# A change to a kernel

A Trainium2 kernel in Tile. Each change is traced through the code before it is run; then its result is given, and at the end why.

## The inputs

From the reference program:

~~~python
D_MODEL = 1024
BATCH = 1
SEQ = 1024
DEPTH = 2
N_MIXERS = 3
EXPAND = 2
D_INNER = EXPAND * D_MODEL
GLA_HEADS = 4
GLA_DK = D_MODEL // GLA_HEADS
GLA_DV = D_INNER // GLA_HEADS
GLA_RANK = 16
GLA_GATE_NORM = 16.0
GLA_CHUNK = 64
DSA_HEADS = 16
DSA_HEAD_DIM = D_INNER // DSA_HEADS
IDX_HEADS = 8
IDX_DIM = 64
TOPK_MAX = 256
Q_BLOCK = 128
ATTN_SCALE = DSA_HEAD_DIM ** -0.5
INDEX_SCALE = (IDX_HEADS ** -0.5) * (IDX_DIM ** -0.5)
CONV_WIDTH = 31
ROPE_THETA = 500000.0
DSA_ROT_DIM = DSA_HEAD_DIM // 4
IDX_ROT_DIM = IDX_DIM // 4
PLE_DIM = 256
ALPHA = (2 * DEPTH) ** 0.25
BETA = (8 * DEPTH) ** -0.25
NORM_EPS = 1e-5
GLA_IN = 2 * GLA_HEADS * GLA_DK + 2 * D_INNER + GLA_RANK
DSA_IN = 2 * D_INNER + 2 * DSA_HEAD_DIM + IDX_HEADS * IDX_DIM + IDX_DIM + IDX_HEADS
CONV_IN = 3 * D_INNER
kernel_name = 'hybrid_gla_dsa_conformer_deepnorm'
_drawn_inputs = setup_inputs
def setup_inputs(seed: int = 0) -> dict:
    key = jax.random.key(seed)
    ks = jax.random.split(key, 24)
    n_gla = len(range(0, DEPTH, N_MIXERS))
    n_dsa = len(range(1, DEPTH, N_MIXERS))
    n_conv = len(range(2, DEPTH, N_MIXERS))
    def normal(k, shape, scale):
        return jax.random.normal(k, shape, jnp.float32) * scale
    x = normal(ks[0], (BATCH, SEQ, D_MODEL), 1.0)
    p = normal(ks[1], (DEPTH, BATCH, SEQ, PLE_DIM), 1.0)
    offsets = jax.random.randint(ks[2], (BATCH, 1), 0, 1024, dtype=jnp.int32)
    positions = offsets + jnp.arange(SEQ, dtype=jnp.int32)[None, :]
    return {
        'x': x,
        'p': p,
        'positions': positions,
        'gla_w_in': normal(ks[3], (n_gla, D_MODEL, GLA_IN), D_MODEL ** -0.5),
        'gla_w_a2': normal(ks[4], (n_gla, GLA_RANK, GLA_HEADS * GLA_DK), GLA_RANK ** -0.5),
        'gla_b_a': normal(ks[5], (n_gla, GLA_HEADS * GLA_DK), 0.1),
        'gla_gn_g': 1.0 + normal(ks[6], (n_gla, D_INNER), 0.02),
        'gla_w_out': normal(ks[7], (n_gla, D_INNER, D_MODEL), BETA * D_INNER ** -0.5),
        'dsa_w_in': normal(ks[8], (n_dsa, D_MODEL, DSA_IN), D_MODEL ** -0.5),
        'dsa_w_out': normal(ks[9], (n_dsa, D_INNER, D_MODEL), BETA * D_INNER ** -0.5),
        'conv_w_in': normal(ks[10], (n_conv, D_MODEL, CONV_IN), D_MODEL ** -0.5),
        'conv_dw_w': normal(ks[11], (n_conv, CONV_WIDTH, D_INNER), CONV_WIDTH ** -0.5),
        'conv_dw_b': normal(ks[12], (n_conv, D_INNER), 0.02),
        'conv_ln_g': 1.0 + normal(ks[13], (n_conv, D_INNER), 0.02),
        'conv_ln_b': normal(ks[14], (n_conv, D_INNER), 0.02),
        'conv_w_out': normal(ks[15], (n_conv, D_INNER, D_MODEL), BETA * D_INNER ** -0.5),
        'ln_g': 1.0 + normal(ks[16], (DEPTH, D_MODEL), 0.02),
        'ln_b': normal(ks[17], (DEPTH, D_MODEL), 0.02),
        'ple_w': normal(ks[18], (DEPTH, PLE_DIM, D_MODEL), 0.5 * PLE_DIM ** -0.5),
        'ple_gate_w': normal(ks[19], (DEPTH, D_MODEL, D_MODEL), D_MODEL ** -0.5),
    }
def setup_inputs(seed=0):
    import zlib
    import numpy as np
    out = dict(_drawn_inputs(seed))
    spreads = {}
    factors = {'gla_w_a2': 2.724, 'gla_b_a': 6.041, 'gla_gn_g': 8.0}
    for name, (base, spread) in spreads.items():
        noise = np.random.default_rng([zlib.crc32(name.encode()), seed]).standard_normal(out[name].shape)
        drawn = base * np.exp(spread * noise) if base else spread * noise
        out[name] = __import__('jax').numpy.asarray(drawn.astype(out[name].dtype))
    for name, factor in factors.items():
        out[name] = (out[name] * factor).astype(out[name].dtype)
    return out
~~~

## The kernel

This version passes the check below. Parts that the changes do not touch are left out, as marked.

~~~python
import heapq
import math
from contextlib import ExitStack
from itertools import cycle
import concourse.bass as bass
import concourse.tile as tile
from concourse import mybir
from concourse._compat import with_exitstack
F32 = mybir.dt.float32
F32R = mybir.dt.float32r
BF16 = mybir.dt.bfloat16
F16 = mybir.dt.float16
# ... lines 13 to 15 left out
OP = mybir.AluOpType
PSUM = bass.MemoryType.PSUM
D = 1024
L = 1024
NH = 2
HT = 512
NK = 8
GH = 4
# ... lines 24 to 40 left out
class Flow:
    def __init__(self, nc):
        self.pe = nc.tensor
        self.now, self.n, self.heap, self.pacers = 0.0, 0, [], []
    def mm(self, out, lhsT, rhs, start, stop):
        n = out.shape[-1] if len(out.shape) == 2 else math.prod(out.shape[1:])
        slow = lhsT.dtype != BF16 and (lhsT.dtype == F32 or n < 256)
        self.pe.matmul(out, lhsT, rhs, start=start, stop=stop)
        self.now += n * (4 if slow else 1) / 2400.0
    def transpose(self, out, in_, ident):
        self.pe.transpose(out, in_, ident)
        self.now += 0.109
    def at(self, t, fn):
        heapq.heappush(self.heap, (t, self.n, fn))
        self.n += 1
    def after(self, dt, fn):
        self.at(self.now + dt, fn)
    def chain(self, *steps):
        (_, first), rest = steps[0], steps[1:]
        first()
        if rest:
            self.after(rest[0][0], lambda: self.chain((0, rest[0][1]), *rest[1:]))
    def req(self, *have):
        if not all(have):
            raise NotReady
    def ordered(self, steps):
        count = [0]
        def wrap(i, f):
            def g():
                self.req(count[0] == i)
                f()
                count[0] += 1
            return g
        return [wrap(i, f) for i, f in enumerate(steps)]
    def one(self, late):
        t, _, fn = heapq.heappop(self.heap)
# ... lines 77 to 92 left out
    def need(self, have):
        late = []
        while not have():
            if self.one(late):
                self.put_back(late)
                late = []
        self.put_back(late)
# ... lines 100 to 106 left out
    def run(self, *gens):
        for g in gens:
            for _ in g:
                self.pace()
class Weights:
    def __init__(self, nc, pool, seq):
        self.nc, self.pool, self.seq = nc, pool, seq
        self.nd = self.ns = self.nu = self.part = 0
        self.due = 0.0
        self.staged, self.parts = {}, {}
# ... lines 117 to 119 left out
    def step(self):
# ... lines 121 to 123 left out
        if i == 0:
            self.loads(n + 1)
            self.parts[n] = tuple(self.pool.tile([128, 1024], F32R, tag=t, name=t, bufs=4) for t in ("whi", "wlo"))
        st = self.staged[n]
        hi, lo = self.parts[n]
# ... lines 129 to 141 left out
            st = self.pool.tile([128, 1024], F32, tag="wst", name="wst", bufs=2)
# ... lines 143 to 151 left out
class Background:
# ... lines 153 to 156 left out
    def pace(self, now):
        if self.gen is not None and now >= self.due:
            self.due = max(self.due, now - 2.0) + self.gap
# ... lines 160 to 169 left out
def trunk_kernel(ctx, tc, x_tok, x_T, p_T, pos, freq, g_q, g_k, g_v, g_z, g_a, g_a2, g_ba, g_gn, g_o,
                 d_q, d_k, d_v, d_z, d_qi, d_ki, d_o, ln_gb, ple_c, gate_c, out):
    nc = tc.nc
    act, dve, pool = nc.scalar, nc.vector, nc.gpsimd
    fl = Flow(nc)
    mm, after, chain = fl.mm, fl.after, fl.chain
    cp = ctx.enter_context(tc.tile_pool(name="cp", bufs=1))
    wp = ctx.enter_context(tc.tile_pool(name="wp", bufs=1))
    xp = ctx.enter_context(tc.tile_pool(name="xp", bufs=1))
    dp = ctx.enter_context(tc.tile_pool(name="dp", bufs=1, space=bass.MemoryType.DRAM))
    ctx.enter_context(tc.manual_schedule())
    def open_pool(stack, name, **kw):
        return stack.enter_context(tc.tile_pool(name=name, bufs=1, reuse_waits="tile", **kw))
    layer0 = ExitStack()
    lp = open_pool(layer0, "lp")
    pp = open_pool(layer0, "pp", space=PSUM)
    seq = []
    def out_keys(w, g):
        return [(("o", g, ch, c), w[g, ch, c]) for ch in range(2) for c in range(2)]
# ... lines 189 to 196 left out
    for half in range(NH):
        for h in range(GH):
            seq += [(("v", h, c), g_v[h, c]) for c in range(4)]
            if h == 0:
                seq += z_keys(0)
            seq += [(("q", 2 * h + d), g_q[2 * h + d]) for d in range(2)]
            seq += [(("k", 2 * h + d), g_k[2 * h + d]) for d in range(2)]
            seq += out_keys(g_o, h - 1) if h else []
            if h < GH - 1:
                seq += z_keys(h + 1)
# ... lines 207 to 229 stand in the diff
    fl.pacers += [W.pace, bg.pace]
    negs = cp.tile([128, 128], F32, name="negs")
    iota = negs.bitcast(I32)
    pool.iota(iota, pattern=[[1, 128]], base=0, channel_multiplier=-1)
    ident = cp.tile([128, 128], F32, name="ident")
    dve.tensor_scalar(ident, iota, 0.0, None, op0=OP.is_equal)
    cmask = cp.tile([128, 128], U8, name="cmask")
    dve.tensor_scalar(cmask, iota, 0.0, None, op0=OP.is_ge)
# ... lines 238 to 245 stand in the diff
    pool.iota(kflip, pattern=[[128, 8]], base=-254, channel_multiplier=1, allow_small_or_imprecise_dtypes=True)
    ba = cp.tile([128, 8], F32, name="ba")
    gn = cp.tile([128, 16], F32, name="gn")
    lngb = cp.tile([128, 2, 2, 8], F32, name="lngb")
    fq = cp.tile([128, 4], F32, name="fq")
    Afs = []
    for i in range(2):
        t = lp.tile([128, 128], F32, name=f"Af{i}")
        pool.memset(t, 0.0)
        Afs.append(t)
    wa2f = lp.tile([128, 256], F32, name="wa2f")
# ... lines 257 to 263 stand in the diff
    rope_s = dp.tile([4, 128, L], F32, name="rope_s")
    kv_s = dp.tile([6, 128, HT], F32, name="kv_s")
    sc_s = dp.tile([3, 128, L], F32, name="sc_s")
    psum = [pp, 3]
    def pbank():
        return psum[0].tile([128, 512], F32, tag="pb", name="pb", bufs=psum[1])
    def lo_part(lo, src, hi):
        dve.tensor_sub(lo, src, hi.bitcast(F32))
    def split(hi, lo, src, done=None):
        def second():
            lo_part(lo, src, hi)
            if done:
# ... lines 276 to 282 stand in the diff
        def put(self, k, src, alloc=None):
            xh, xl = alloc(k) if alloc else (x_tile(), x_tile())
            def done():
                self.t[k] = xh, xl
            split(xh, xl, src, done)
        def __getitem__(self, k):
            fl.need(lambda: self.t[k] is not None)
            return self.t[k]
    def fm_block(key, X, evac):
        hi, lo = W.take(key)
        ps = pbank()
        n = 0
        for k in range(NK):
            xh, xl = X[k]
            ks = slice(k * 128, k * 128 + 128)
            for l, r in ((hi, xh), (hi, xl), (lo, xh)):
                mm(ps, l[:, ks], r, n == 0, n == 23)
# ... lines 300 to 304 left out
    def narrow(w, n, t):
        st = wp.tile([128, NK, 16], F32, tag="wsm", name="wsm")
# ... lines 307 to 309 left out
        def fill():
            act.activation(t8[:, :, 0:n], st[:, :, :n], AF.Copy)
# ... lines 312 to 314 left out
    def narrow_mm(X, w8):
        ps = pbank()
        i = 0
        for k in range(NK):
            for r in X[k]:
                mm(ps, w8[:, k, :], r, i == 0, i == 15)
# ... lines 321 to 332 left out
    def a_phase(X, wah):
        ps = narrow_mm(X, wah)
        A = t2k("ah", F32R, 4)
# ... lines 336 to 361 left out
            def f():
                act.activation(ta[:, d], ta[:, d], AF.Exp, scale=-1.0)
                act.activation(ta[:, d], ta[:, d], AF.Ln, bias=1.0)
            return f
        def scan(d):
            def f():
                for c in range(4):
                    cs = slice(c * 128, c * 128 + 128)
                    dve.tensor_tensor_scan(m[:, d, cs], m[:, d, cs], ta[:, d, cs], 0.0,
                                           op0=OP.add, op1=OP.subtract)
# ... lines 372 to 392 left out
    def v_phase(u, X):
        h = u["h"]
        banks = [pbank(), pbank()] + [pp.tile([128, 512], F32, tag="U", name="U", bufs=2) for _ in range(2)]
        for c in range(4):
            hi, lo = W.take(("v", h, c))
            for t in range(4):
                ts = slice(t * 128, t * 128 + 128)
                for kk in range(2):
                    xh, xl = X[2 * c + kk]
                    ws = slice(kk * 512, kk * 512 + 512)
                    first, last = c == 0 and kk == 0, c == 3 and kk == 1
# ... lines 404 to 407 left out
                if c == 3:
                    vh, vl = t2k("v", F32R), t2k("v", F32R)
                    def done(vh=vh, vl=vl, t=t):
                        u["v"][t] = vh, vl
                    split(vh, vl, banks[t], done)
    def qk_phase(u, X):
        h = u["h"]
        qh = lp.tile([128, 2, HT], F32R, tag="qh", name="qh")
        ql = lp.tile([128, 2, HT], F32R, tag="ql", name="ql")
        def ev_q(d):
            def f(ps):
                fl.need(lambda: "q" in u)
                q = u["q"][:, d]
                def done():
                    if d:
                        u["qhl"] = qh, ql
                chain((0, lambda: dve.scalar_tensor_tensor(q, ps, 1.0 / 16.0, q, op0=OP.mult, op1=OP.mult)),
                      (0.9, lambda: split(qh[:, d], ql[:, d], q, done)))
            return f
        def ev_k(d):
            def f(ps):
                dve.tensor_mul(u["k"][:, d], ps, u["k"][:, d])
# ... lines 430 to 434 left out
    def z_phase(u, X):
        h = u["h"]
        zt = lp.tile([128, 4, HT], F32, tag="z", name="z", bufs=2)
        for b in range(4):
            def ev(ps, b=b):
# ... lines 440 to 446 left out
    def core_steps(u):
        h, half = u["h"], u["half"]
        fl.need(lambda: "qhl" in u and "D" in u)
        q, k, Dt, v = u["q"], u["k"], u["D"], u["v"]
        qh, ql = u["qhl"]
        u["ss"] = cp.tile([128, 4], F32, tag="ss", name="ss", bufs=2)
        u["rs"] = cp.tile([128, 4], F32, tag="rs", name="rs", bufs=2)
        st = {}
# ... lines 455 to 458 left out
        def make_S(c):
            parts = [[lp.tile([128, 512], F32R, tag=f"S{n}{d}", name="S") for n in "hl"] for d in range(2)]
# ... lines 461 to 463 left out
                def f():
                    dve.scalar_tensor_tensor(parts[d][1], R[h][:, d], Dt[:, d, c:c + 1], parts[d][0].bitcast(F32),
                                             op0=OP.mult, op1=OP.subtract)
                    if d:
                        st["S", c] = parts
                        st["made", c] = True
                return f
            chain((0, high(0)), (0.6, high(1)), (0.5, low(0)), (0.6, low(1)))
        def s1(c):
            def f():
# ... lines 474 to 476 left out
                tr = pp.tile([128, 3, 128], F32, tag="tr", name="tr")
# ... lines 478 to 502 left out
            def f():
                if not makes_state(c):
                    return
                fl.req(("kt", c) in st, v[c] is not None, not has_state(c) or ("made", c) in st)
                kh, kl = st.pop(("kt", c))
                vh, vl = v[c]
                for d in range(2):
                    ps = pp.tile([128, 512], F32, tag="U", name="U", bufs=2)
                    mm(ps, kh[:, d], vh, True, False)
                    mm(ps, kh[:, d], vl, False, False)
                    mm(ps, kl[:, d], vh, False, True)
                    if has_state(c):
                        dve.scalar_tensor_tensor(R[h][:, d], R[h][:, d], Dt[:, d, c:c + 1], ps,
                                                 op0=OP.mult, op1=OP.add)
                    else:
                        dve.tensor_copy(R[h][:, d], ps)
            return f
        def s3(c):
            def f():
                cs = slice(c * 128, c * 128 + 128)
                fl.req(("A", c) in st, v[c] is not None, not has_state(c) or ("S", c) in st)
                Ah, Al = st.pop(("A", c))
                vh, vl = v[c]
                ps = pp.tile([128, 512], F32, tag="o", name="o")
                ops = [(Ah, vh), (Al, vh), (Ah, vl)]
                if has_state(c):
                    for d, (sh, sl) in enumerate(st.pop(("S", c))):
                        ops += [(qh[:, d, cs], sh), (ql[:, d, cs], sh), (qh[:, d, cs], sl)]
                for i, (l, r) in enumerate(ops):
                    mm(ps, l, r, i == 0, i == len(ops) - 1)
                ot = lp.tile([128, 512], F32, tag="ot", name="ot", bufs=2)
                dve.tensor_copy(ot, ps)
                junk = lp.tile([128, 512], BF16, tag="junk", name="junk")
                act.activation(junk, ps, AF.Square, accum_out=u["ss"][:, c:c + 1])
                st["o", c] = ot
                u["late"] = c == 3
                if c < 3:
                    after(0.3, lambda: make_S(c + 1))
            return f
        def s4(c):
            def f():
                cs = slice(c * 128, c * 128 + 128)
                fl.req(("o", c) in st, "z" in u, h == 0 or u["prev"].get("out", 0) > c)
                ot = st.pop(("o", c))
                ps = pp.tile([128, 4, 128], F32, tag="oT", name="oT")
                for b in range(4):
                    fl.transpose(ps[:, b], ot[:, b * 128:b * 128 + 128], ident)
                uf = lp.tile([128, 4, 128], F32, tag="uf", name="uf", bufs=2)
                uh, ul = t2k("u", F32R), t2k("u", F32R)
                def done():
                    rc = slice(c, c + 1)
                    pool.tensor_scalar(u["rs"][:, rc], u["ss"][:, rc], 1.0 / 512.0, EPS, op0=OP.mult, op1=OP.add)
                    pool.tensor_tensor(u["rs"][:, rc], u["rs"][:, rc], mhalf[:, rc], op=OP.pow)
                    u["u"][c] = uh, ul
                chain((0, lambda: dve.tensor_mul(uf, ps, u["z"][:, :, cs])),
                      (0.8, lambda: split(uh, ul, uf.rearrange("p b t -> p (b t)"), done)))
# ... lines 559 to 561 left out
    def accumulate(parts, U, y, ch, rs=None, norm=None):
        nb = 2 * len(parts)
        for t in range(4):
            ps = pbank()
            n = 0
            for b in range(nb):
                uh, ul = U(t, b)
# ... lines 569 to 583 left out
    def out_phase(u, y, norm=None):
# ... lines 585 to 587 left out
        for ch in range(2):
# ... lines 589 to 593 left out
    def load_p(layer, half, alloc):
        P = []
        for k in range(2):
            st = xp.tile([128, HT], F32, tag="xst", name="xst", bufs=2)
            nc.sync.dma_start(st, p_T[layer, k, :, half * HT:half * HT + HT])
            ph, pl = alloc(), alloc()
            after(3.0, lambda ph=ph, pl=pl, st=st: split(ph, pl, st))
            P.append((ph, pl))
        return P
# ... lines 603 to 611 left out
            def stats():
                for c in range(2):
                    dve.bn_stats(st8[:, t, c], y[:, t, c * 512:c * 512 + 512])
                dve.bn_aggr(mv[:, t], st8[:, t])
                power()
# ... lines 617 to 622 left out
    def tail(layer, Pt, y, y_done, final, tp, xps, x_alloc, tmp, turned=None):
        ple = [tp.tile([128, 4, HT], F32, tag="z", name="ple", bufs=2) for _ in range(2)]
        X1 = [None] * NK
        X = XT()
# ... lines 627 to 635 left out
        for c in range(2):
            hi, lo = W.take(("p", layer, c))
            for b in range(4):
                ps = pbank()
                n = 0
                for k in range(2):
                    ph, pl = Pt[k]
# ... lines 643 to 660 left out
        for b in range(NK):
            def ev(ps, b=b):
                sg = tmp()
                def gated():
                    dve.tensor_mul(sg, sg, ple[b // 4][:, b % 4])
                    dve.tensor_add(X1[b], X1[b], sg)
# ... lines 667 to 700 left out
    def rope(x, c, s, swap, tmp, then):
        ab = []
        def first():
# ... lines 704 to 708 left out
        def second():
            dve.tensor_add(x, *ab)
        chain((0, lambda: None), (0.8, first), (1.6, second), (0.7, then))
    def small_head(half, X, f32t, alloc, qalloc, tmp, spsum, kih, kil, res):
# ... lines 713 to 730 left out
        def weights():
            pt = spsum()
# ... lines 733 to 751 left out
    def small_kv(half, X, f32t, alloc, tmp, spsum, kh, kl, vh, vl, res):
        hs = slice(half * HT, half * HT + HT)
        ch, sh = alloc(F32), alloc(F32)
# ... lines 755 to 757 left out
        def ev_k(ps):
            def done():
                res["k"] = True
# ... lines 761 to 763 left out
        def ev_v(ps):
            def turn():
                pt = spsum()
                for t in range(4):
                    fl.transpose(pt[:, t * 128:t * 128 + 128], vf[:, t * 128:t * 128 + 128], ident)
                def done():
                    res["v"] = True
# ... lines 771 to 784 left out
            def f():
                fl.req(res["q"][i] is not None, "w" in res, "ki" in res)
                e2 = max(e, 256)
                ps = ipsum()
                q = res["q"][i][:, t * 128:t * 128 + 128]
                mm(ps[:, :e2], q, kih[:, a:a + e2], True, False)
                mm(ps[:, :e2], q, kil[:, a:a + e2], False, True)
                r = rtile()
                w = res["w"][:, t, i:i + 1]
                d = sc[:, a:a + e]
                def add():
                    if i == 0:
                        dve.tensor_scalar(d, r[:, :e], w, None, op0=OP.mult)
                    else:
                        dve.scalar_tensor_tensor(d, r[:, :e], w, d, op0=OP.mult, op1=OP.add)
                    if i == 7 and a + e == n:
                        dve.copy_predicated(sc[:, n - 128:], fmask, negs)
                chain((0, lambda: act.activation(r[:, :e], ps[:, :e], AF.Relu)), (0.8, add))
            return f
        return fl.ordered([step(i, a, e) for i in range(8) for a, e in cuts(n)])
    def topk_steps(Ts, scs, sp, junk, tmp, on_act=()):
# ... lines 806 to 864 left out
        for j in range(nt):
# ... lines 866 to 870 left out
            dve.tensor_scalar(rem[:, j:j + 1], cnt[:, j:j + 1], -1.0, float(TOPK), op0=OP.mult, op1=OP.add)
# ... lines 872 to 877 left out
            dve.scalar_tensor_tensor(c, c, rem[:, j:j + 1], e, op0=OP.is_le, op1=OP.mult)
# ... lines 879 to 881 left out
            dve.tensor_scalar(bias_t[Ts[j]], c, -1.0, HIDE, op0=OP.add, op1=OP.mult)
            yield
    def causal_bias(T):
        n = 128 * T
        if n:
            pool.memset(bias_t[T][:, :n], 0.0)
        dve.tensor_scalar(bias_t[T][:, n:n + 128], fmask, -HIDE, None, op0=OP.mult)
    def spread(steps, start, length):
        for i, f in enumerate(steps):
            fl.at(start + length * (i + 0.5) / len(steps), f)
    B = 512 * 24 / 2400.0
    ups = lambda: pp.tile([128, 512], F32, tag="U", name="U", bufs=2)
    def start_half(half):
        X = XT()
        units = [{"half": half, "h": h, "last": half == NH - 1, "v": [None] * 4, "u": [None] * 4} for h in range(GH)]
        X.y = xp.tile([128, 4, D], F32, tag="y", name="y")
# ... lines 898 to 901 left out
        def feed():
# ... lines 903 to 907 left out
                load(k, 2)
            if half == 0:
                nc.sync.dma_start(ba, g_ba)
                nc.sync.dma_start(gn, g_gn)
                nc.sync.dma_start(lngb, ln_gb)
                nc.sync.dma_start(fq, freq)
            for k in range(NK):
                X.put(k, raw[:, k])
                yield
                if k == 2:
                    wah = narrow(g_a, 16, lp.tile([128, 1024], F32R, tag="e2", name="wah"))
                    g_load(0)
            g_split(units[0])
            units[0]["wah"] = wah()
            yield
        return X, units, feed()
    def feed_by(feeder, start, gap):
        due = [start]
        def feed_more(now):
            if now >= due[0]:
                due[0] = now + gap
# ... lines 929 to 932 left out
        fl.pacers.append(feed_more)
    for half in range(NH):
        hs = slice(half * HT, half * HT + HT)
        if half == 0:
            X, units, feeder = start_half(0)
# ... lines 938 to 941 left out
        else:
            X, units, feeder = nxt
        y = X.y
        def load_y(y=y, half=half):
            nc.sync.dma_start(y, x_tok[half * HT:(half + 1) * HT, :].rearrange("(t p) d -> p t d", p=128))
            for t in range(4):
                pool.tensor_scalar(y[:, t], y[:, t], ALPHA, 0.0, op0=OP.mult, op1=OP.add)
        if half == 0:
            for T in range(2):
                causal_bias(T)
        for h, u in enumerate(units):
            if h == 0:
                fl.run(v_phase(u, X))
                for _ in feeder:
# ... lines 956 to 959 left out
                def first_z():
                    zp = z_phase(u, X)
                    for i, _ in enumerate(zp):
# ... lines 963 to 974 left out
            bulk, n = [], 0
# ... lines 976 to 987 left out
            if h == GH - 1:
                Pt = load_p(0, half, lambda: t2k("ah", F32R, 4))
            else:
                fl.need(lambda: u.get("late"))
        norm, y_done = norm_steps(y, lp)
# ... lines 993 to 995 left out
        def gate_x(k):
            if k < 4:
                return t2k("u", F32R), t2k("u", F32R)
            if k < 6:
                return tuple(lp.tile([128, 512], F32R, tag=f"S{n}{k - 4}", name="S") for n in "hl")
            if k == 6:
                gate_x.q = [lp.tile([128, 2, HT], F32R, tag=t, name=t) for t in ("qh", "ql")]
            return tuple(t[:, k - 6] for t in gate_x.q)
        X = XT()
        def final(b, t, X=X, hs=hs):
            nc.sync.dma_start(x2s[b, :, hs], t)
            X.put(b, t)
        fl.run(tail(0, Pt, y, y_done, final, lp, ups, gate_x,
                    lambda: lp.tile([128, HT], F32, tag="uf", name="sg", bufs=2)))
        if half == 0:
            alloc = lambda dt=F32R: t2k("v", dt)
            zz = [lp.tile([128, 4, HT], F32, tag="z", name="zz", bufs=2) for _ in range(2)]
            zi = iter([zz[i // 4][:, i % 4] for i in range(8)])
            f32t = lambda: next(zi)
            tmp = lambda: lp.tile([128, HT], F32, tag="uf", name="rt", bufs=2)
            res = {}
            kih, kil = alloc(), alloc()
            fl.run(small_head(0, X, f32t, alloc, lambda: t2k("u", F32R), tmp, ups, kih, kil, res))
            kh, kl, vh, vl = alloc(), alloc(), alloc(), alloc()
            tags = cycle((("U", 2), ("o", 1), ("U", 2), ("oT", 1)))
            def ipsum():
                tag, bufs = next(tags)
                return pp.tile([128, 512], F32, tag=tag, name="ix", bufs=bufs)
            scs = [sc0[:, 0:384], sc0[:, 384:896]]
            rt = lambda: lp.tile([128, HT], F32, tag="ot", name="rl", bufs=2)
            steps = [f for T in (2, 3) for f in index_steps(T, scs[T - 2], res, kih, kil, ipsum, rt)]
            spread(steps, fl.now + 1.5, 2 * B + 4.5)
            nxt = start_half(1)
            next(nxt[2])
            def kv():
                for i, _ in enumerate(small_kv(0, X, f32t, alloc, tmp, ups, kh, kl, vh, vl, res)):
                    if i == 8:
                        feed_by(nxt[2], fl.now + 0.7, 1.2)
                    yield
            fl.run(kv())
            fl.drain()
            for i, t in enumerate((kih, kil, kh, kl, vh, vl)):
                nc.sync.dma_start(kv_s[i], t.bitcast(F32))
            bg.set(topk_steps([2, 3], scs, cp, lambda: lp.tile([128, 512], BF16, tag="tkj", name="tkj"),
                              lambda: lp.tile([128, HT], F16, tag="tk", name="tk", bufs=2)), 3.0)
        else:
            fl.drain()
    layer0.close()
# ... lines 1044 to 1050 stand in the diff
    vT = [l1.tile([128, 8, 128], F32R, name=f"vT{i}") for i in range(2)]
    tabs = [l1.tile([32, HT], F32, name=f"tab{i}") for i in range(2)]
    scp = ExitStack()
# ... lines 1054 to 1060 stand in the diff
    tmp2 = lambda: small_tile("rt")
# ... lines 1062 to 1069 stand in the diff
            rope(qf[0:32], tabs[0], tabs[1], swap_h, tmp2, lambda: split(qh, ql, qf, done))
        yield from fm_block(("dq", h), X, ev)
    def dz_phase(st, h, X):
        def ev(ps):
            fl.need(lambda: h < 3 or ("u", h - 3) in st)
            z = small_tile("z", F32, 3)
            def gate():
                dve.scalar_tensor_tensor(z, z, 1.0, ps, op0=OP.add, op1=OP.mult)
                st["z", h] = z
            chain((0, lambda: act.activation(z, ps, AF.Tanh, scale=0.5)), (0.7, gate))
        yield from fm_block(("dz", h), X, ev)
    def load_x2(X, y, half):
        for i in range(2):
            nc.sync.dma_start(tabs[i], rope_s[i, 0:32, half * HT:(half + 1) * HT])
        def load(k):
            st = xp.tile([128, HT], F32, tag="xst", name="xst", bufs=2)
            nc.sync.dma_start(st, x2s[k, :, half * HT:(half + 1) * HT])
            return st
        X.y = y()
        st = load(0)
# ... lines 1090 to 1095 left out
            yield
    def by_token(y, k, st):
        ps = pbank()
        for t in range(4):
# ... lines 1100 to 1120 stand in the diff
                    ps = spsum()
                    for i, (l, r) in enumerate(((qh, kT[0]), (qh, kT[1]), (ql, kT[0]))):
                        mm(ps[:, :e2], l[:, ts_], r[:, a:a + e2], i == 0, i == 2)
                    dve.tensor_tensor_reduce(P[:, a:a + e], ps[:, :e], bias_t[T][:, a:a + e], op0=OP.add, op1=OP.min,
                                             scale=-ATTN_SCALE, scalar=lim, accum_out=mx)
                    lim = mx
# ... lines 1127 to 1190 stand in the diff
            h = 2 * js[0] + b
            fl.need(lambda: ("u", h) in st)
            return tuple(x[:, t * 128:t * 128 + 128] for x in st["uhl", h])
        yield from accumulate(parts, U, y, ch, None, norm)
        if ch:
            st["out"] = 2 * js[-1] + 2
    def gate_tiles(tp):
# ... lines 1198 to 1207 stand in the diff
    f32t = lambda: ip.tile([128, HT], F32, tag="zf", name="zf", bufs=3)
    kI = [ip.tile([128, L], F32R, name=f"kI{i}") for i in range(2)]
    for i in range(2):
        nc.sync.dma_start(kI[i][:, 0:HT].bitcast(F32), kv_s[i])
    nb = slice(HT, L)
    res, st = {}, {}
    fl.run(small_head(1, X, f32t, alloc, lambda: ip.tile([128, HT], F32R, tag="u", name="qi", bufs=8), tmp2,
                      spsum, kI[0][:, nb], kI[1][:, nb], res))
# ... lines 1216 to 1219 left out
    steps = [f for T in range(4, 8) for f in index_steps(T, scs[T - 4], res, kI[0], kI[1], spsum, rt)]
    spread(steps, fl.now + 2.0, 50.0)
    v0, v1 = (vT[i][:, 4:].rearrange("p t d -> p (t d)") for i in range(2))
    fl.run(small_kv(1, X, f32t, alloc, tmp2, spsum, kT[0][:, nb], kT[1][:, nb], v0, v1, res))
    X = XT()
    for _ in load_x2(X, lambda: xp.tile([128, 4, D], F32, tag="y", name="y"), 0):
# ... lines 1226 to 1232 stand in the diff
        hs = slice(half * HT, half * HT + HT)
        atp = ExitStack()
        ap = open_pool(atp, "at")
        if half == 0:
# ... lines 1237 to 1272 stand in the diff
        tlp = ExitStack()
        tp = open_pool(tlp, "tl")
        turned = []
        gx = gate_tiles(tp)
        tail_gen = tail(1, Pt, y, y_done, lambda b, t, hs=hs: nc.sync.dma_start(out[b * 128:(b + 1) * 128, hs], t),
                        tp, spsum, lambda k: (next(gx), next(gx)), tmp1, turned)
        if half == 0:
            X = XT()
            feeder = load_x2(X, lambda: xp.tile([128, 4, D], F32, tag="y", name="y"), 1)
            due = [fl.now + 8.0]
            def feed_more(now):
                if now >= due[0] and turned:
                    due[0] = now + 1.6
# ... lines 1286 to 1289 left out
            fl.pacers.append(feed_more)
        fl.run(tail_gen)
        fl.drain()
        if half == 0:
            for _ in feeder:
# ... lines 1295 to 1301 left out
def _layout(i):
# ... lines 1303 to 1306 left out
    r["x_T"] = i["x"][0].T.reshape(NK, 128, L)
# ... lines 1308 to 1313 left out
    r["g_ba"] = i["gla_b_a"][0].reshape(8, 128).T
    r["g_gn"] = i["gla_gn_g"][0].reshape(16, 128).T
# ... lines 1316 to 1354 left out
~~~

## The check

Each version is built for the chip and then run in the instruction-level simulator with its race detector on. The run must end, and the outputs must be finite and agree with the reference within bounds. A version can fail by a data race, a semaphore race, a deadlock, NaN or inf, wrong values, a read of memory that it has not written, or a refusal by the build. The simulator fills memory that was never written with NaN and refuses most reads of bytes that still belong to an earlier tile. Tile gives a tile its slot at its first write; tiles of one tag take their slots in the order in which the code first writes them, while other ready work may be reordered; a deadlock over slots is found when the kernel is built.

## Change 1, to the kernel above

~~~diff
--- before.py
+++ after.py
@@ -207,23 +207,33 @@
         seq += out_keys(g_o, GH - 1)
         seq += tail_keys(0)
         seq += small_keys()
-    def slot_outs(h):
-        g = h // 4 - 1
-        return [((2 * g, 2 * g + 1), h % 4)] if h >= 4 and h % 4 < 2 else []
-    last_outs = [((6, 7), ch) for ch in range(2)]
-    def do_keys(outs):
-        return [(("do", j, ch), d_o[j // 2, ch, j % 2]) for js, ch in outs for j in js]
-    dq = lambda h: (("dq", h), d_q[h])
-    dz = lambda h: (("dz", h), d_z[h])
+    def slots(half):
+        yield [("z", 1)] if half == 0 else [("z", 0), ("q", 1), ("z", 1)]
+        for h in range(16):
+            units = [("q", h + 2)] if h < 14 else []
+            if h < 12:
+                units.append(("z", h + 2))
+            elif h > 13:
+                units.append(("z", h))
+            g = h // 4 - 1
+            if g >= 0 and h % 4 == 0:
+                units.append(("o", (2 * g, 2 * g + 1), 0))
+            elif g >= 0 and h % 4 == 1:
+                units.insert(0, ("o", (2 * g, 2 * g + 1), 1))
+            elif h > 13:
+                units.append(("o", (6,), h - 14))
+            yield units
+    def first_units(half):
+        return [("q", 0), ("z", 0), ("q", 1)] if half == 0 else [("q", 0)]
+    last_outs = [("o", (7,), ch) for ch in range(2)]
+    def unit_keys(u):
+        if u[0] == "o":
+            return [(("do", j, u[2]), d_o[j // 2, u[2], j % 2]) for j in u[1]]
+        return [(("d" + u[0], u[1]), (d_q if u[0] == "q" else d_z)[u[1]])]
     for half in range(NH):
-        seq += [dq(0), dz(0), dq(1)]
-        for h in range(16):
-            if h + 2 < 16:
-                seq.append(dq(h + 2))
-            if h + 1 < 16:
-                seq.append(dz(h + 1))
-            seq += do_keys(slot_outs(h))
-        seq += do_keys(last_outs)
+        for units in (first_units(half), *slots(half), last_outs):
+            for u in units:
+                seq += unit_keys(u)
         seq += tail_keys(1)
     W = Weights(nc, wp, seq)
     bg = Background()
@@ -238,8 +248,6 @@
     fmask = cp.tile([128, 128], U8, name="fmask")
     dve.tensor_scalar(fmask, iota, 0.0, None, op0=OP.is_gt)
     pool.memset(negs, NEG)
-    zeros = cp.tile([128, 128], BF16, name="zeros")
-    pool.memset(zeros, 0.0)
     mhalf = cp.tile([128, 4], F32, name="mhalf")
     dve.memset(mhalf, -0.5)
     kflip = cp.tile([128, 8], F32, name="kflip")
@@ -257,7 +265,7 @@
     pool.memset(wa2f, 0.0)
     R = [lp.tile([128, 2, 512], F32, name=f"R{h}") for h in range(GH)]
     carry = cp.tile([128, GH, 2], F32, name="carry")
-    cp.tile([128, 88], F32, name="pad")
+    cp.tile([128, 24], F32, name="pad")
     sc0 = lp.tile([128, 896], F32, name="sc0")
     bias_t = {T: cp.tile([128, 128 * T + 128], BF16, name=f"bias{T}") for T in range(4)}
     x2s = dp.tile([NK, 128, L], F32, name="x2s")
@@ -276,7 +284,7 @@
                 done()
         chain((0, lambda: act.activation(hi, src, AF.Copy)), (0.9, second))
     def x_tile():
-        return xp.tile([128, HT], F32R, tag="x", name="x", bufs=18)
+        return xp.tile([128, HT], F32R, tag="x", name="x", bufs=16)
     class XT:
         def __init__(self):
             self.t = [None] * NK
@@ -1044,7 +1052,7 @@
     ctx1 = ctx.enter_context(ExitStack())
     l1 = open_pool(ctx1, "l1")
     pp = open_pool(ctx1, "pp1", space=PSUM)
-    psum[:] = [pp, 2]
+    psum[:] = [pp, 3]
     for T in range(4, 8):
         bias_t[T] = l1.tile([128, 128 * T + 128], BF16, name=f"bias{T}")
     kT = [l1.tile([128, L], F32R, name=f"kT{i}") for i in range(2)]
@@ -1054,7 +1062,7 @@
     sp = open_pool(scp, "sc")
     scs = [sp.tile([128, 128 * T + 128], F32, name=f"sc{T}") for T in range(4, 8)]
     def spsum():
-        return pp.tile([128, 512], F32, tag="S", name="S", bufs=3)
+        return pp.tile([128, 512], F32, tag="S", name="S", bufs=4)
     def small_tile(tag, dt=F32, bufs=2):
         return l1.tile([128, HT], dt, tag=tag, name=tag, bufs=bufs)
     tmp1 = lambda: small_tile("uf")
@@ -1062,8 +1070,8 @@
     def q_phase(st, h, X):
         def ev(ps):
             qf = small_tile("qf")
-            fl.need(lambda: h < 3 or st.get(("A", h - 3)) == 3)
-            qh, ql = small_tile("q", F32R, 6), small_tile("q", F32R, 6)
+            fl.need(lambda: h < 2 or st.get(("A", h - 2)) == 3)
+            qh, ql = small_tile("q", F32R, 4), small_tile("q", F32R, 4)
             def done():
                 st["q", h] = qh, ql
             act.activation(qf, ps, AF.Copy)
@@ -1100,21 +1108,24 @@
             fl.transpose(ps[:, t * 128:t * 128 + 128], st[:, t * 128:t * 128 + 128], ident)
         act.activation(y[:, :, k * 128:k * 128 + 128], ps.rearrange("p (t c) -> p t c", c=128), AF.Copy,
                        scale=ALPHA)
-    def attend(st, h, half, ap):
-        stats = lambda n: ap.tile([128, 1], F32, tag="st" + n, name="st" + n, bufs=8)
+    def attend(st, h, half, ap, sq, turn_at):
+        base = 4 * half
+        groups = [[(j, max(0, min(j - base, 2)))] for j in range(base + 2)] + [[(base + 2, 2), (base + 3, 2)]]
+        G, nb = len(groups), half + 1
         def get(*keys):
             fl.req(*(k in st for k in keys))
             return [st[k] for k in keys]
         def A(t):
             def f():
-                T = 4 * half + t
+                T = base + t
                 n = 128 * T + 128
                 (qh, ql), = get(("q", h))
-                fl.req(h < 2 or st["tr"] >= (h - 1) * len(trs))
+                fl.req(h == 0 or ("D", h - 1, t) in st)
                 st["A", h] = t
                 ts_ = slice(t * 128, t * 128 + 128)
-                P = ap.tile([128, n], F32, tag=f"P{t}", name="P", bufs=2)
-                mx, sm = stats("m"), stats("s")
+                P = ap.tile([128, n], F32, tag=f"P{t}", name="P")
+                ms = ap.tile([128, 2], F32, tag="ms", name="ms", bufs=8)
+                mx, sm = ms[:, 0:1], ms[:, 1:2]
                 lim = 3.0e38
                 for a, e in cuts(n):
                     e2 = max(e, 256)
@@ -1127,64 +1138,73 @@
                 def scaled():
                     dve.reciprocal(sm, sm)
                     pool.tensor_scalar(P, P, sm, 0.0, op0=OP.mult, op1=OP.add)
-                    st["P", h, t] = P
+                def turned():
+                    fl.req(st["x"] == nb * h)
+                    dve.transpose(sq.rearrange("p (j t r) -> p j t r", t=4, r=32)[:, :n // 32, t],
+                                  P.rearrange("p (j r) -> p j r", r=32))
+                    st["D", h, t] = True
                 chain((0, lambda: None),
                       (0.9, lambda: act.activation(P, P, AF.Exp, scale=-1.0, bias=mx, accum_out=sm)),
                       (0.7 + n / 1200.0, scaled))
+                fl.at(max(fl.now + 2.2 + n / 400.0, turn_at + n / 700.0 * t), turned)
             return f
-        base = 4 * half
-        groups = [[(j, max(0, min(j - base, 2)))] for j in range(base + 2)] + [[(base + 2, 2), (base + 3, 2)]]
-        def tr(g):
+        def move(i):
             def f():
-                Ps = get(*(("P", h, t) for t in range(4)))
-                fl.req(st["tr"] - st["pv"] < 3, st["tr"] - st["ev"] < 2)
-                st["tr"] += 1
-                pt = pp.tile([128, 4, 128], F32, tag="pt", name="pt", bufs=2)
-                n = 0
-                for j, t0 in groups[g]:
-                    for t in range(t0, 4):
-                        if j <= base + t:
-                            fl.transpose(pt[:, n], Ps[t][:, j * 128:j * 128 + 128], ident)
-                        else:
-                            mm(pt[:, n], zeros, zeros, True, True)
-                        n += 1
+                get(*(("D", h, t) for t in range(4)))
+                fl.req(st["x"] == nb * h + i, st["pv"] >= (h * G - (0 if i else G - 4) if half else (h - 1) * G))
+                PT = ap.tile([128, 4, HT], F32R, tag=f"PT{i}", name="PT", bufs=2 - half)
+                sq4 = sq.rearrange("p (j b c) -> p j b c", b=4, c=128)
+                for a in range(4):
+                    for b in range(4):
+                        nc.sync.dma_start(PT[32 * b:32 * b + 32, :, 128 * a:128 * a + 128].bitcast(F32),
+                                          sq4[32 * a:32 * a + 32, 4 * i:4 * i + 4, b])
+                st["x"] += 1
+                st["PT", h, i] = PT
+            return f
+        def parts(g):
+            def f():
+                (j, t0), n = groups[g][0], len(groups[g])
+                PT, = get(("PT", h, j // 4))
+                fl.req(st["sp"] - st["pv"] < 3)
+                st["sp"] += 1
+                lo = PT[:, j % 4:j % 4 + n].rearrange("p j (a c) -> p j a c", c=128)[:, :, :, 32 * t0:]
                 ph = ap.tile([128, HT], F32R, tag="ph", name="ph", bufs=3)
-                pl = ap.tile([128, HT], F32R, tag="pl", name="pl", bufs=3)
-                n *= 128
-                def done():
-                    st["PT", h, g] = ph, pl
-                    st["ev"] += 1
-                split(ph[:, :n], pl[:, :n], pt.rearrange("p t s -> p (t s)")[:, :n], done)
+                hi = ph[:, :n * (HT - 128 * t0)].rearrange("p (j a c) -> p j a c", j=n, a=4)
+                def second():
+                    (dve if half else pool).tensor_sub(lo, lo.bitcast(F32), hi.bitcast(F32))
+                    st["parts", h, g] = hi, lo
+                chain((0, lambda: act.activation(hi, lo.bitcast(F32), AF.Copy)), (0.8, second))
             return f
         def pv(g):
             first, last = g == 0, g == len(groups) - 1
             def f():
-                (ph, pl), *z = get(("PT", h, g), *([("z", h)] if last else []))
-                fl.req(h < 6 or st["out"] >= h - 5, not first or st.get("done", -1) == h - 1)
+                (ph, pl), *z = get(("parts", h, g), *([("z", h)] if last else []))
+                fl.req(not first or st.get("done", -1) == h - 1, not last or h < 5 or st["out"] >= h - 4)
                 st["pv"] += 1
                 if first:
                     st["o", h] = pp.tile([128, HT], F32, tag="o", name="o")
-                    st["uhl", h] = tuple(ap.tile([128, HT], F32R, tag="u", name="u", bufs=12)
-                                         for _ in range(2))
                 o = st["o", h]
-                c = 0
-                for j, t0 in groups[g]:
-                    n = 512 - 128 * t0
+                o3 = o.rearrange("p (a c) -> p a c", c=128)
+                for n, (j, t0) in enumerate(groups[g]):
                     for i, (l, r) in enumerate(((vT[0], ph), (vT[0], pl), (vT[1], ph))):
-                        mm(o[:, t0 * 128:], l[:, j], r[:, c:c + n], first and i == 0, j == base + 3 and i == 2)
-                    c += n
+                        mm(o3[:, :, 32 * t0:], l[:, j], r[:, n], first and i == 0, j == base + 3 and i == 2)
                 if last:
-                    uh, ul = st["uhl", h]
+                    uh, ul = st["uhl", h] = tuple(ap.tile([128, HT], F32R, tag="u", name="u", bufs=10)
+                                                  for _ in range(2))
                     uf = tmp1()
                     st["done"] = h
+                    by_tile = lambda x, a: x.rearrange("p (t a q) -> p t a q", t=4, a=4)[:, :, a]
+                    def gated():
+                        for a in range(4):
+                            dve.scalar_tensor_tensor(by_tile(uf, a), o3[:, a].rearrange("p (t q) -> p t q", t=4),
+                                                     0.5, by_tile(z[0], a), op0=OP.mult, op1=OP.mult)
                     def done():
                         st["u", h] = True
-                    chain((0, lambda: dve.scalar_tensor_tensor(uf, o, 0.5, z[0], op0=OP.mult, op1=OP.mult)),
-                          (0.8, lambda: split(uh, ul, uf, done)))
+                    chain((0, gated), (1.1, lambda: split(uh, ul, uf, done)))
             return f
-        trs = [tr(g) for g in range(len(groups))]
-        pvs = [pv(g) for g in range(len(groups))]
-        return [fl.ordered(x) for x in ([A(t) for t in range(4)], trs, pvs)]
+        n = range(len(groups))
+        return [fl.ordered(x) for x in ([A(t) for t in range(4)], [parts(g) for g in n], [pv(g) for g in n],
+                                     [move(i) for i in range(nb)])]
     def dsa_out(st, js, ch, y, norm=None):
         parts = [W.take(("do", j, ch)) for j in js]
         def U(t, b):
@@ -1198,10 +1218,8 @@
         for tag, bufs in (("z", 3), ("qf", 2), ("rt", 2)):
             for _ in range(bufs):
                 yield small_tile(tag, F32R, bufs)
-        for _ in range(2):
-            yield x_tile()
         while True:
-            yield tp.tile([128, HT], F32R, tag="gx", name="gx", bufs=7)
+            yield tp.tile([128, HT], F32R, tag="gx", name="gx", bufs=9)
     ixp = ExitStack()
     ip = open_pool(ixp, "ip")
     alloc = lambda dt=F32R: ip.tile([128, HT], dt, tag="v", name="v", bufs=4)
@@ -1226,7 +1244,11 @@
         fl.now += 0.5
         fl.pace()
     y = X.y
-    fl.run(q_phase(st, 0, X), dz_phase(st, 0, X), q_phase(st, 1, X))
+    def unit(u, norm=None):
+        if u[0] == "o":
+            return dsa_out(st, u[1], u[2], y, norm)
+        return (q_phase if u[0] == "q" else dz_phase)(st, u[1], X)
+    fl.run(*(unit(u) for u in first_units(0)))
     fl.drain()
     ixp.close()
     for half in range(NH):
@@ -1237,36 +1259,34 @@
             tk = lambda: sp.tile([128, L], F16, tag="tk", name="tk", bufs=2)
             bg.set(topk_steps([4, 5, 6, 7], scs, l1, tk, tk, on_act=(1, 2, 3)), 1.8)
         else:
-            fl.run(q_phase(st, 0, X), dz_phase(st, 0, X), q_phase(st, 1, X))
-        st["tr"] = st["ev"] = st["pv"] = st["out"] = 0
-        S = [attend(st, h, half, ap) for h in range(16)]
-        core = 11.2 if half else 4.7
-        start = fl.now
-        spread(S[0][0], start, 3.0)
-        start += 1.0
-        for h in range(16):
-            outs = slot_outs(h)
-            n = (h + 2 < 16) + (h + 1 < 16) + sum(len(js) for js, _ in outs)
-            dur = n * B + core
-            A_next = S[h + 1][0] if h + 1 < 16 else []
-            _, trs, pvs = S[h]
-            spread(A_next, start - (3.0 if h else 0.0), dur)
-            spread(trs, start, dur * 0.95)
-            spread(pvs, start + 4.5, dur * 0.95)
-            start += dur
-        for h in range(16):
-            bulk = []
-            if h + 2 < 16:
-                bulk.append(q_phase(st, h + 2, X))
-            if h + 1 < 16:
-                bulk.append(dz_phase(st, h + 1, X))
-            fl.run(*bulk)
-            for js, ch in slot_outs(h):
-                fl.run(dsa_out(st, js, ch, y))
-        Pt = load_p(1, half, lambda: small_tile("q", F32R, 6))
+            fl.run(*(unit(u) for u in first_units(1)))
+        sq = ap.tile([128, (4 * half + 4) * HT], F32, name="sq")
+        pool.memset(sq, 0.0)
+        st["x"] = st["sp"] = st["pv"] = st["out"] = 0
+        core = 8.6 if half else 3.6
+        plan = list(slots(half))
+        durs = [sum(len(u[1]) if u[0] == "o" else 1 for u in units) * B + (core if h >= 0 else core / 2)
+                for h, units in enumerate(plan, -1)]
+        starts = [fl.now + sum(durs[:i]) for i in range(len(durs))]
+        S = [attend(st, h, half, ap, sq, starts[h] + (8.8 if half else 7.0)) for h in range(16)]
+        for h, (start, dur) in enumerate(zip(starts, durs), -1):
+            if h >= 0:
+                _, parts, pvs, moves = S[h]
+                if half:
+                    fl.at(start - 4.0, moves[0])
+                    fl.at(start + 0.3, moves[1])
+                else:
+                    fl.at(start - 2.5, moves[0])
+                spread(parts, start + (8.0 if half else 5.5), dur - (8.4 if half else 6.5))
+                spread(pvs, start + (9.6 if half else 7.5), dur - (9.4 if half else 7.5))
+            if h < 15:
+                spread(S[h + 1][0], start + 0.8, dur - (11.0 if half else 7.3))
+        for units in plan:
+            fl.run(*(unit(u) for u in units))
+        Pt = load_p(1, half, lambda: small_tile("q", F32R, 4))
         norm, y_done = norm_steps(y, l1)
-        for js, ch in last_outs:
-            fl.run(dsa_out(st, js, ch, y, norm if ch else None))
+        for u in last_outs:
+            fl.run(unit(u, norm if u[2] else None))
         fl.drain()
         st.clear()
         atp.close()
~~~

### Trace

1. Hunks in order.
 - Sequence: `slots`, `first_units`, `last_outs` and `unit_keys` replace the q/z/out weight order.
 - `zeros` goes, and `pad` shrinks from 88 to 24 floats.
 - Tag `x` goes from 18 to 16 slots.
 - PSUM of layer 1: `pb` 2→3, `S` 3→4, `pt` removed.
 - `q_phase`: `q` 6→4 slots, gate at h-2.
 - `attend`: DVE transposes into `sq`, DMAs into `PT`, `parts`, permuted `pv`; `P` single, `u` 10 slots.
 - `gate_tiles`: two `x_tile` yields become `gx` 9.
 - `unit` and the driver are rewritten; `load_p` uses `q` with 4.

2. PSUM: new total pb 3 + S 4 + o 1 = 8 banks; old 2+3+2+1 = 8. `pt` was taken only by the removed `tr`, among the printed lines. Closed.

3. Does every q, z and out unit occur once, in the order taken? Half 0: q0 z0 q1, then z1. Slot h=0: q2 z2; h=5: `("o",(0,1),1)` first, q7, z7; h=12: q14, out (4,5) ch 0; h=13: out (4,5) ch 1, q15; h=14: z14, out 6 ch 0; h=15: z15, out 6 ch 1; then 7 twice. z2..z13 come from `h < 12`. Half 1 moves z0, q1, z1 into the first slot. `seq` and the driver walk the same generators, so the keys match.

4. Is the block permutation right? `dve.transpose` gives 32×32 blocks only, as the Trainium skill's VectorE page says. Thus `sq[32a+r, J, t, c] = P_t[32a+c, 32J+r]`. With J = 4j+b, the DMA puts it at `PT[32b+r, j, 128a+32t+c]`. The partition is the key inside tile j; the column is query 128t+32a+c. `o3[:, a]` split as (t q), against `(t a q)` in `uf` and `z`, restores it. Correct. Each DMA steps partitions in dim 0 only, [32,4,128] on both sides.

5. Masked blocks: half 0, group 2 is (2,2),(3,2). Tile t=2 has n=384, so it writes J 0..11. Key tile 3 for t=2 is J 12..15, never written by a transpose, but `pool.memset(sq, 0.0)` wrote zeros. Half 1 is alike with `sq` of 4096 columns. Shapes: `ph[:, :2*(512-256)]` is 512, viewed [2,4,64]; `lo` is [2,4,64]. The first group has t0=0 and starts on the whole bank; later columns accumulate. No NaN arises.

6. Slots of `PT`. Half 1, one buffer: move 0 of head h needs pv ≥ 7h-3 = 7(h-1)+4, so key tiles 0..3 of the previous head were read; move 1 needs 7h. Half 0, two buffers: pv ≥ 3(h-1), so head h-2 is finished. `ph`: `sp - pv < 3` matches three buffers. `P`: A(h,t) needs D(h-1,t), the last reader. `sq`: `turned` needs x == nb*h, so all moves of head h-1 are already written.

7. `u`: ten tiles, five heads. Last pv of h=5 needs out ≥ 1; slot 5 opens with ch 1, giving 4. h=9 needs 5, and slot 9's first unit gives 8. h=13 needs 9, and slot 13 gives 12; h=15 needs 11. The outs themselves need u0..3, u4..7, u8..11, whose gates are at most 7, with 8 available by then. z(h+2) in slot h needs u(h-1), already permitted. No cycle.

8. `q`: two heads live. q(h+2) waits for A(h)==3, and A(h) is due in slot h-1. Does `load_p` overtake A(15)? A(15) is due in slot 14, and its D(14,t) about 7 to 13 µs after slot 13's start, so A(15) is written before `load_p` splits 3 µs after slot 15. Slot 15 alone is over 13 µs. It closes with margin by the planned times.

9. Can `turned` be written before `scaled`? `starts[0]` is the slot before head 0, so `starts[h]` is the slot in which A(h) runs. Half 0, t=3: `turned` is at least 2.2+1.28 = 3.48 after A; `scaled` is 0.9+0.7+0.43 = 2.03 after A, plus the lateness of the exp step. The heap orders by time, so only lateness above 1.45 µs inverts them. One `fm_block` step over k is 3*512/2400 = 0.64 µs, and a PV group adds 0.64, about 1.3. Inside `accumulate` the yields stand in the omitted lines 569 to 583. Twelve matmuls without a yield would be 2.56 µs; that spacing is not printed. Half 1, n=1024, has about 3.1 µs of margin. This is a residual risk of wrong values, not shown.

10. Step 9 for t=0: A falls near 1.6 and `turn_at` near 7, so it is wide. Head 0 in half 0 has spread length 6.9-7.3 < 0, which gives reversed times; `fl.ordered` retries in index order. Closed.

11. `x` at 16. Layer 1: `load_x2` for half 0 follows the whole of `small_kv`; the half-1 feeder follows slot 15. Both take 16 slots with no other user, since the gate tiles left. Layer 0: `next(nxt[2])` runs before `small_kv(0, X, ...)`. If that first step reaches `X.put(0, ...)`, it takes slots whose tiles `small_kv` still reads, and the build would find a slot deadlock; with 18 there were two spare. Whether a yield stands earlier is in the omitted lines 903 to 907. The later feed begins at i == 8, after the v block's first k, at 1.2 µs per k against 0.64 µs of reading, which fits 16 slots if the first step only starts loads. Open, and the sharpest unseen point.

12. Space. Attention pool half 0: before P 10240 + parts 12288 + u 24576 = 47104; after 5120 + sq 8192 + PT 16384 + ph 6144 + u 20480 = 56320, so +9216. Half 1: 63488 to 72704, also +9216. Returned: x 4096, q 4096, zeros and pad 512. Net is about +512 before the smaller statistics tiles. `gx` +4096 equals x −4096. The full total cannot be formed.

13. Operands: `pool.tensor_sub` reads SBUF only. The transpose is F32 SBUF to SBUF with both dimensions multiples of 32. The two-input subtraction has full-partition operands, one quadrant. Each gating instruction has one PSUM tensor input. The matmul rhs `[128,4,c]` has 256 or more columns, one bank. `.bitcast(F32)` around the DMA matches the existing loads, and `lo` is rewritten as F32R before matmul use. The Trainium skill allows VectorE no more than one tensor input from PSUM, which holds here.

14. Weighing: layout, masking, counters and key order all close. The riskiest new access is the transpose overwriting `sq` while earlier DMAs read it, closed by `fl.req(st["x"] == nb * h)` with Tile's tracked dependencies. What remains is the `x` reduction in layer 0 (a deadlock if real), then tight space, then step 9. None is shown by printed lines, so the forecast is a pass with moderate confidence.

Verdict before the run: it passes the check (chance of passing: 66 in 100).

### Result

The version deadlocked.

~~~text
DeadlockException: Deadlock detected!
Tile x_4386 (needed by I-4388, InstActivation from kernel.py::285) is waiting for a slot of tag 'x' (without tag= or offset=, a tile's tag is its name) of pool 'xp' (bufs=16); all of that tag's slots are held by x_3871, x_3872, x_3913, x_3914, x_3955, x_3956, x_3997, x_3998, x_4039, x_4040, x_4081, x_4082, x_4123, x_4124, x_4173, x_4174.
Tile ix_4459 (needed by I-4460, InstMatmult from kernel.py::48) is waiting for a slot of tag 'U' of pool 'pp' (bufs=2); all of that tag's slots are held by ix_4417, ix_4435.
Tile wst_4423 (needed by I-4424, InstDMACopy from kernel.py::143) is waiting for a slot of tag 'wst' (without tag= or offset=, a tile's tag is its name) of pool 'wp' (bufs=2); all of that tag's slots are held by wst_4308, wst_4354.
If the tiles on a line above must be live at the same time, raise bufs= for their tag or give some of them another tag.
  line 1371, in kernel: with tile.TileContext(nc) as tc:
~~~

## Trying a fix

Step 11 found this. `x_4386`, needed by `I-4388` in `split`, is half 1's first `X.put`, while all 16 `x` slots hold half 0's tiles. It precedes the first index tile `ix_4417`, so `next(nxt[2])` reached the put. That step must stop after its loads.

~~~diff
--- before.py
+++ after.py
@@ -920,4 +920,6 @@
                 nc.sync.dma_start(lngb, ln_gb)
                 nc.sync.dma_start(fq, freq)
+            if half:
+                yield
             for k in range(NK):
                 X.put(k, raw[:, k])
~~~

With the new yield the early step only starts loads. The feeder's first paced step, after `i == 8`, takes the pair of `X[0]`; with 18 slots, that step's put of `k == 1` took the same pair. The old margin returns without more space, half 0 is unchanged, and the later `v_phase` leaves time for the put that comes one step later. Step 9's order of `turned` and `scaled` remains a risk that the deadlock may have hidden. Chance of passing: 66 in 100.

The patched version gave wrong values.

~~~text
output 0 (1, 1024, 1024): relative error 5.048e-02 (under 2e-2 is asked for); farthest at (0, 551, 773): -0.7676915526390076 for 0.17837178707122803
~~~

### A second try, on top of the first

The first fault is gone: the version now builds and runs, so wrong values that the deadlock hid show. Output 0 is off by 5.048e-02 against 2e-2. The likely cause is step 9's. `turned` transposes `P` but requires only `st["x"]`; the change dropped `st["P", h, t] = P`, the mark of scaled weights. After A, `turned` is due at 2.2+n/400 or later, `scaled` at 0.7+n/1200 after the exp runs. With n=640, the size at token 551, that is 3.8 against 1.23 plus the exp's time. Twelve matmuls without a yield (2.56) plus another step's matmuls would put the exp past 2.57, so `turned` could copy undivided weights. Their spacing rests on left-out lines. The mark must return and `turned` require it; longer delays would only guess.

~~~diff
--- before.py
+++ after.py
@@ -1141,6 +1141,7 @@
                     dve.reciprocal(sm, sm)
                     pool.tensor_scalar(P, P, sm, 0.0, op0=OP.mult, op1=OP.add)
+                    st["P", h, t] = True
                 def turned():
-                    fl.req(st["x"] == nb * h)
+                    fl.req(("P", h, t) in st, st["x"] == nb * h)
                     dve.transpose(sq.rearrange("p (j t r) -> p j t r", t=4, r=32)[:, :n // 32, t],
                                   P.rearrange("p (j r) -> p j r", r=32))
~~~

The transpose now follows `scaled` in program order whatever the lateness, and Tile orders the two over `P`. `scaled` waits for no transpose, so the requirement closes no cycle, and it takes no space. A postponed `turned` is retried, as other steps are; it delays only D, the moves and the next head's A. The main doubt is the diagnosis: the message names no instruction, and a different ordering slip in the rewritten attention could give an error of this size. Chance of passing: 66 in 100.

The patched version passed the check.

The pass confirms both patches together; the second was never run without the first. The last one cures the fault for the check: `turned` gains one needed order and gives up only an early transpose. The version was not run on a chip. The cause's matmul spacing guesses at left-out lines. The 3.8 µs given for n=640 is only the least delay after A: by the plan `turn_at` puts that tile's `turned` 8.8 µs after the slot's start and its A at about 3.1 µs or earlier, so the inversion at token 551 needs more lateness than the try counts. "it delays only D, the moves and the next head's A" is false: `parts` and `pv` wait too. No printed message shows `ix_4417` to be "the first index tile".

## Why change 1 failed

A tile's first write needs a free slot, and under `tc.manual_schedule()`, as here, the instructions that release it must not wait behind that write in the in-order queues; the message gives the slot rule. Before the change one spare pair covered the early put.

The second rule: Tile orders accesses to `P` as the code writes them, so a transpose written before the division reads undivided weights without a race. Before the change `tr` required the mark that `scaled` set.

On a chip. The build stops while the instructions are being ordered, so no program exists and nothing reaches a chip.

The trace in hindsight. Step 11 named the first fault but left it open on the chance of a yield inside the omitted lines. The only yields printed in `feed` come after a put, and `next(nxt[2])` precedes `fl.run(kv())`. The cut from 16 + 2 slots to 16 deserved a forecast of deadlock.

Step 14 then ranked this risk below a pass, saying "None is shown by printed lines", although the call order and both slot counts are printed.

Step 9 found the second fault and called it a residual risk. The run with wrong values, and the pass once `turned` requires the mark, bear it out; which heads came too early was not shown. The step worked out half 0 for t=3 only. For t=1 in half 0's slots of three or four units `turned` is due 2.84 µs after A and `scaled` 1.81 µs after it. The margin is 1.03 µs, below the step's own estimate of 1.3 µs of lateness. Its "about 3.1 µs of margin" for n=1024 is too high, in the two-unit slots too: A's own matmuls move `fl.now` on before `turned` is placed, so `turn_at` does not set the time. In every slot `turned` comes about 2.2 + 2.56 = 4.76 µs after A and `scaled` 2.45 µs after it, which leaves about 2.3 µs. A missing requirement should have been weighed as a fault, whatever the planned margin.

Step 8's "about 7 to 13 µs after slot 13's start" is too short: slot 13 has three units, and the same floor puts D(14,3) near 15.1 µs in half 0 and 18.2 µs in half 1. Its conclusion about `load_p` stands by the planned times.

The byte sums of step 12 recount correctly.

To carry over. When the slots of a tag are cut to exactly one live set, check every generator advanced early with `next()`. If its first step writes a tile of that tag before the last reads of the old set are written, the in-order queues of `tc.manual_schedule()` can close a cycle. And where two steps on one tile are placed by planned times and the second needs the first one's result, with nothing else that fixes their order, require the first one's mark in the second.
